# A change to a kernel

A Trainium2 kernel in raw Bass. Each change is traced through the code before it is run; then its result is given, and at the end why.

## The inputs

From the reference program:

~~~python
D_MODEL = 1024
BATCH = 1
SEQ = 256
DEPTH = 2
HEAD_DIM = 64
ROPE_THETA = 10000.0
A_HEADS = 8
A_CONFIGS = ((128, 1), (512, 4), (2048, 16))
B_HEADS = 8
B_KV_HEADS = 2
B_WINDOW = 128
C_HEADS = 8
IDX_HEADS = 8
IDX_DIM = 64
TOPK_MAX = 256
QUERY_BLOCK = 128
BAND_BLOCK = 128
D_FF = 2816
LN_EPS = 1e-5
DN_ALPHA = (2 * DEPTH) ** 0.25
DN_BETA = (8 * DEPTH) ** -0.25
A_W = A_HEADS * HEAD_DIM
B_QW = B_HEADS * HEAD_DIM
B_KW = B_KV_HEADS * HEAD_DIM
C_W = C_HEADS * HEAD_DIM
IN_SIZES = (A_W, A_W, A_W,
            B_QW, B_KW, B_KW,
            C_W, HEAD_DIM, HEAD_DIM,
            IDX_HEADS * IDX_DIM, IDX_DIM, IDX_HEADS,
            D_MODEL, D_MODEL, D_MODEL)
D_IN = sum(IN_SIZES)
D_ATTN = D_MODEL // 2
ATTN_HEADS = D_ATTN // HEAD_DIM
Q_BLOCK = 128
D_CONV = D_MODEL // 4
CONV_K = 3
D_POOL = D_MODEL // 4
POOL_WINDOWS = (2, 4, 8, 16)
POOL_GROUPS = len(POOL_WINDOWS)
POOL_GROUP_DIM = D_POOL // POOL_GROUPS
POOL_OUT_DIM = D_MODEL // POOL_GROUPS
def setup_inputs(seed=0):
    out = dict(first_inputs(seed))
    for name, value in second_inputs(seed + 1).items():
        if name != "x":
            out[name + "_2"] = value
    return out
def setup_inputs(seed=0):
    import zlib
    import numpy as np
    out = dict(_drawn_inputs(seed))
    spreads = {}
    factors = {'sink_b': 8.0, 'q_norm_g_2': 8.0, 'k_norm_g_2': 8.0, 'norm_ffn_g_2': 2.988}
    for name, (base, spread) in spreads.items():
        noise = np.random.default_rng([zlib.crc32(name.encode()), seed]).standard_normal(out[name].shape)
        drawn = base * np.exp(spread * noise) if base else spread * noise
        out[name] = __import__('jax').numpy.asarray(drawn.astype(out[name].dtype))
    for name, factor in factors.items():
        out[name] = (out[name] * factor).astype(out[name].dtype)
    return out
~~~

## The kernel

This version passes the check below. Parts that the changes do not touch are left out, as marked.

~~~python
from contextlib import ExitStack
import numpy as np
import concourse.bass as bass
from concourse import mybir
F32 = mybir.dt.float32
F32R = mybir.dt.float32r
I32 = mybir.dt.int32
ALU = mybir.AluOpType
ACT = mybir.ActivationFunctionType
AX = mybir.AxisListType.X
P = 128
SEQ, DM, LAYERS = 256, 1024, 2
TT = SEQ // P
KT = DM // P
# ... lines 15 to 17 left out
PANEL = 512
FJ = DFF // 256
RING = 3
# ... lines 21 to 30 left out
PHASES = ["ffn", "mix1", "ffn"] * LAYERS + ["mix2", "ffn"] * LAYERS
PH2 = 3 * LAYERS
CHUNKS = {"ffn": 3 * FJ, "mix1": 36, "mix2": 30}
BASE = [sum(CHUNKS[kind] for kind in PHASES[:ph]) for ph in range(len(PHASES) + 1)]
G = [base // RING for base in BASE]
# ... lines 36 to 73 left out
def build_program(nc, d, out):
    with ExitStack() as ctx:
        def sem(name):
            return ctx.enter_context(nc.semaphore(name))
        def sb(name, shape, dt=F32, scope=ctx):
            return scope.enter_context(nc.sbuf_tensor(name, shape, dt))
        def bank(name):
            return ctx.enter_context(nc.psum_tensor(name, [P, PANEL], F32))
        A = [bank("bankA0"), bank("bankA1")]
        O = [bank(f"bankO{i}") for i in range(4)]
        T = [bank("bankT0"), bank("bankT1")]
# ... lines 85 to 88 left out
        with ExitStack() as down:
            hT_hi = sb("hT_hi", [P, 2, SEQ], F32R, scope=down)
            hT_lo = sb("hT_lo", [P, 2, SEQ], F32R, scope=down)
            last_hi = sb("last_hi", [P, 2, SEQ], F32R, scope=down)
            last_lo = sb("last_lo", [P, 2, SEQ], F32R, scope=down)
# ... lines 94 to 117 left out
        oT_hi["A"] = sb("oT_hiA", [P, 4, SEQ], F32R)
        oT_lo["A"] = sb("oT_loA", [P, 4, SEQ], F32R)
        pT = sb("pT", [P, CH])
        w_raw = sb("w_raw", [P, RING, CH])
        x = sb("x", [P, TT, DM])
# ... lines 123 to 133 left out
        qk_var = sb("qk_var", [P, 2, TT, HEADS])
        qk_rstd = sb("qk_rstd", [P, 2, TT, HEADS])
        minus_half = sb("minus_half", [P, 16])
        pos_i = sb("pos_i", [P, TT], I32)
        pos_f = sb("pos_f", [P, TT])
        with ExitStack() as ff:
            gb = sb("gb", [P, 2, DM], scope=ff)
            h_sb = sb("h_sb", [P, 512], scope=ff)
            th_sb = sb("th_sb", [P, 512], scope=ff)
            hn = sb("hn", [P, TT, DM], scope=ff)
            mix_gain = sb("mix_gain", [P, DM], scope=ff)
            spare_hi = sb("spare_hi", [P, CH], F32R, scope=ff)
            spare_lo = sb("spare_lo", [P, CH], F32R, scope=ff)
            own_hi = sb("own_hi", [P, CH], F32R, scope=ff)
            own_lo = sb("own_lo", [P, CH], F32R, scope=ff)
        with ExitStack() as mx:
            q_raw = sb("q_raw", [P, TT, PANEL], scope=mx)
            rope_out = sb("rope_out", [P, TT, PANEL], scope=mx)
            S_sb = sb("S_sb", [P, 6, PANEL], scope=mx)
            merged = S_sb[:, 0:4, :].rearrange("p (t n) c -> p t (n c)", t=TT)
            misc = sb("misc", [P, TT, MISC_W], scope=mx)
            gates = sb("gates", [P, TT, 3 * DM], scope=mx)
            bias_c = sb("bias_c", [P, TT, SEQ], scope=mx)
            max8 = sb("max8", [P, TT, 8], scope=mx)
            nmax = sb("nmax", [P, TT, 3, HEADS], scope=mx)
            rsum = sb("rsum", [P, TT, 3, HEADS], scope=mx)
            rinv = sb("rinv", [P, TT, HEADS], scope=mx)
            sinkm = sb("sinkm", [P, TT, HEADS], scope=mx)
            tmp = sb("tmp", [P, PANEL], scope=mx)
            qb_T = sb("qb_T", [P, 4, SEQ], scope=mx)
            with ExitStack() as first:
                first_hi = sb("first_hi", [P, CH], F32R, scope=first)
                first_lo = sb("first_lo", [P, CH], F32R, scope=first)
            qi_T = sb("qi_T", [P, 4, SEQ], scope=mx)
            qc_T = sb("qc_T", [P, 4, SEQ], scope=mx)
            kx_T = sb("kx_T", [P, 4, SEQ], scope=mx)
            va = sb("va", [P, TT, 512], scope=mx)
            sink = sb("sink", [P, HEADS], scope=mx)
        q2_T, k2_T = qi_T, qc_T
        oT_hi["D"], oT_lo["D"] = oT_hi["B"], oT_lo["B"]
        cx_sb, cb_sb = qb_T[:, 0:2, :], qb_T[:, 2:4, :]
        u_pad = misc[:].rearrange("p t c -> p (t c)")[:, 0:2 * (LAG + SEQ)].rearrange("p (c s) -> p c s", c=2)
        kx_flat = kx_T[:].rearrange("p a b -> p (a b)")
        run_a = kx_flat[:, 0:2 * (LAG + SEQ)].rearrange("p (c s) -> p c s", c=2)
        neg_cT = kx_flat[:, 2 * (LAG + SEQ):2 * (LAG + SEQ) + SEQ]
        window_d = bias_c
        logf_wide = pT[:, 0:2 * P].rearrange("p (t c) -> p t c", t=TT)
        ang = pT[:, 0:TT * HD].rearrange("p (t e) -> p t e", t=TT)
        turns = pT[:, TT * HD:2 * TT * HD].rearrange("p (t e) -> p t e", t=TT)
        relu = pT[:, 0:1024].rearrange("p (b c) -> p b c", b=2)
        qa_T = qi_T
        xT_raw = hn[:].rearrange("p t c -> p (t c)").rearrange("p (k s) -> p k s", k=KT)
        addend = [tmp[:], pT[:, 3 * PANEL:4 * PANEL]]
        consts_loaded = sem("consts_loaded")
        masks_loaded = sem("masks_loaded")
        waits_met = sem("waits_met")
        x_loaded = sem("x_loaded")
        ones_set = sem("ones_set")
# ... lines 192 to 197 stand in the diff
        setup_act = sem("setup_act")
        half_set = sem("half_set")
        raw_loaded = [sem(f"raw_loaded{i}") for i in range(RING)]
        hi_done = sem("hi_done")
        lo_done = sem("lo_done")
        chunk_used = sem("chunk_used")
        x_ready = sem("x_ready")
        xT_psum = sem("xT_psum")
        xT_hi_done = sem("xT_hi_done")
        xT_lo_done = sem("xT_lo_done")
        gu_ready = sem("gu_ready")
        th_ready = sem("th_ready")
        t1_done = sem("t1_done")
        h_ready = sem("h_ready")
        hT_psum = sem("hT_psum")
        hT_hi_done = sem("hT_hi_done")
        hT_lo_done = sem("hT_lo_done")
        acc_ready = sem("acc_ready")
        ln_step = [sem(f"ln_step{tok}") for tok in range(TT)]
        var_ready = sem("var_ready")
        rstd_ready = sem("rstd_ready")
        gb_loaded = sem("gb_loaded")
        stored = sem("stored")
        sink_loaded = sem("sink_loaded")
        rope_step = sem("rope_step")
        rope_done = sem("rope_done")
        acc_step = sem("acc_step")
        smax_step = sem("smax_step")
        sink_exp = sem("sink_exp")
        merge_step = sem("merge_step")
        hn_ready = sem("hn_ready")
        row_sq = [sem(f"row_sq{tok}") for tok in range(TT)]
        gain_loaded = sem("gain_loaded")
        small_loaded = sem("small_loaded")
        scale_loaded = sem("scale_loaded")
        qk_step = sem("qk_step")
        qk_var_ready = sem("qk_var_ready")
        qk_rstd_ready = sem("qk_rstd_ready")
        qk_half = sem("qk_half")
        qk_done = sem("qk_done")
        wf_hi_done = sem("wf_hi_done")
        wf_lo_done = sem("wf_lo_done")
        f_step = sem("f_step")
        f_exp = sem("f_exp")
        conv_step = sem("conv_step")
        conv_hi_done = sem("conv_hi_done")
        conv_lo_done = sem("conv_lo_done")
        pool_step = sem("pool_step")
        pool_made = sem("pool_made")
        pool_hi_done = sem("pool_hi_done")
        pool_lo_done = sem("pool_lo_done")
        scaled = sem("scaled")
        pads_set = sem("pads_set")
        pool_half = sem("pool_half")
        class Mixer:
            def __init__(self, tag, jobs, order, total, last_chunk, ready_no):
                self.ticket = {job: k for k, job in enumerate(jobs)}
                self.uses = [sum(k % 4 == b for k in range(len(jobs))) for b in range(4)]
# ... lines 256 to 285 left out
        def used_count(ph, i):
            return BASE[ph] + i + 1 + RING
        slots, freed_by, in_ring = {}, {}, []
        for ph, kind in enumerate(PHASES):
# ... lines 290 to 301 left out
        def slot(ph, i):
            return slots[ph, i]
        def wait_slot(act, ph, i, used):
            if used is not None:
                act.wait_ge(chunk_used, used)
            elif (ph, i) in freed_by:
                act.wait_ge(chunk_used, freed_by[ph, i])
# ... lines 309 to 316 left out
        def act_split(act, ph, g, i, n=CH, used=None):
            act.wait_ge(raw_loaded[i % RING], loaded(g, i))
            wait_slot(act, ph, i, used)
            act.activation(cut(W_HI[slot(ph, i)], n), cut(w_raw[:, i % RING, :], n), ACT.Copy).then_inc(hi_done, 1)
# ... lines 321 to 326 left out
        def act_part(act, i):
# ... lines 328 to 332 left out
            act.activation(W_HI[slot(0, h)][:, lo:hi], w_raw[:, h, lo:hi], ACT.Copy).then_inc(part_hi if i in EARLY_PARTS else hi_done, 1)
        def dve_part(dve, i):
# ... lines 335 to 339 left out
            dve.tensor_tensor(W_LO[slot(0, h)][:, lo:hi], w_raw[:, h, lo:hi], W_HI[slot(0, h)][:, lo:hi].bitcast(F32),
                              ALU.subtract).then_inc(part_lo if i in EARLY_PARTS else lo_done, 1)
        def dve_split(dve, ph, g, i, n=CH):
            dve.wait_ge(hi_done, chunk_no(g, i))
            dve.tensor_tensor(cut(W_LO[slot(ph, i)], n), cut(w_raw[:, i % RING, :], n), cut(W_HI[slot(ph, i)], n).bitcast(F32),
# ... lines 345 to 349 left out
        def pe_part(pe, at, dst, tok, k0, nk, first, last, hiT, loT, n=PANEL, col=0, pitch=PANEL):
            for t in range(nk):
                c = t * pitch + col
                mm = three(pe, dst[:, 0:n], hiT[:, k0 + t, tok * P:(tok + 1) * P],
                           loT[:, k0 + t, tok * P:(tok + 1) * P],
                           W_HI[at][:, c:c + n], W_LO[at][:, c:c + n],
                           first and t == 0, last and t == nk - 1)
            return mm
        def x_source(ph):
            return (hn, hn_ready, (ph - PH2) * 4) if ph >= PH2 and PHASES[ph] in ("mix2", "ffn") else (x, x_ready, ph * 4)
# ... lines 360 to 368 left out
        def keep_busy(pe, count):
            for i in range(count):
                pe.matmul(O[3][:, :], xT_hi[:, 0, 0:P], xT_hi[:, 0:4, 0:P], start=True, stop=True,
                          skip_group_check=True)
        def next_transposes(pe, ph, half):
            if ph < LAST:
# ... lines 375 to 379 left out
        def pe_start_panel(pe, g, banks, ready):
            for kt in range(KT):
# ... lines 382 to 388 left out
                for tok in range(TT):
                    mm = pe_part(pe, slot(0, h), banks[tok], tok, kt, 1, kt == 0, kt == KT - 1, xT_hi, xT_lo, col=t * PANEL)
                    if tok == 0 and kt == KT - 1:
                        mm.then_inc(ready, 1)
                if t == 3:
                    mm.then_inc(chunk_used, 1)
        def pe_first_panel(pe, ph, g, banks, ready, n=PANEL):
            for tok in range(TT):
                for h in range(2):
                    pe.wait_ge(xT_lo_done, ph * 4 + (2 * tok + h + 1))
                    pe.wait_ge(lo_done, chunk_no(g, h) + RING)
                    pe_part(pe, slot(ph, h), banks[tok], tok, 4 * h, 2, h == 0, False, xT_hi, xT_lo, n)
# ... lines 401 to 404 left out
                    mm = pe_part(pe, slot(ph, h), banks[tok], tok, 4 * h + 2, 2, False, h == 1, xT_hi, xT_lo, n, col=2 * PANEL)
                    if tok == 1:
                        mm.then_inc(chunk_used, 1)
# ... lines 408 to 411 left out
        def act_xT(act, ph, tok, halves=(0, 1)):
# ... lines 413 to 416 left out
        def act_start(act, part):
            act.wait_ge(xT_loaded[part], 16)
            o = (slice(None), slice(2 * part, 2 * part + 2), slice(None))
            act.activation(xT_hi[o], xT_raw[o], ACT.Copy).then_inc(xT_hi_done, 1)
        def dve_start(dve, part):
            dve.wait_ge(xT_hi_done, part + 1)
            o = (slice(None), slice(2 * part, 2 * part + 2), slice(None))
            dve.tensor_tensor(xT_lo[o], xT_raw[o], xT_hi[o].bitcast(F32), ALU.subtract).then_inc(xT_lo_done, 1)
        def dve_xT(dve, ph, tok, halves=(0, 1)):
            for half in halves:
                dve.wait_ge(xT_hi_done, ph * 4 + (2 * tok + half + 1))
                o = (slice(None), slice(4 * half, 4 * half + 4), slice(tok * P, (tok + 1) * P))
                dve.tensor_tensor(xT_lo[o], T[half].rearrange("p (k c) -> p k c", k=4),
                                  xT_hi[o].bitcast(F32), ALU.subtract).then_inc(xT_lo_done, 1)
        def sp_ffn(sp, ph, w_in, w_out, after_first=None):
# ... lines 432 to 453 left out
            if ph < LAST and PHASES[ph + 1] == "mix2":
                sp.wait_ge(x_ready, ph * 4 + 4)
# ... lines 456 to 478 left out
        def pe_ffn(pe, ph):
            g, f = G[ph], FFNS.index(ph)
            def down_half(i, tok, n, first, last, hi, lo):
                return pe_part(pe, slot(ph, i), O[2 * tok + n], tok, 0, 2, first, last, hi, lo, col=n * PANEL, pitch=DM)
            def down(i, tok, first, last, hi, lo):
                for n in range(2):
                    mm = down_half(i, tok, n, first, last, hi, lo)
                return mm
            def gate_up_half(gg, i, h):
                pe.wait_ge(lo_done, chunk_no(gg, i + h) + RING)
                for tok in range(TT):
                    mm = pe_part(pe, slot(ph, i + h), A[tok], tok, 4 * h, 4, h == 0, h == 1, xT_hi, xT_lo)
                    if h == 1 and tok == 0:
                        mm.then_inc(gu_ready, 1)
                mm.then_inc(chunk_used, 2 if i + h == 29 else 1)
# ... lines 494 to 502 left out
                mm.then_inc(hT_psum, 1)
            def hT_made(count):
                pe.wait_ge(hT_lo_done, f * HT_STEPS + count)
            if ph == 0:
                pe_start_panel(pe, g, O[0:2], gu_ready)
            else:
                pe_first_panel(pe, ph, g, O[0:2], gu_ready)
            if ph == 0:
                pe.wait_ge(part_lo, 7)
                for tok in range(TT):
                    pe_part(pe, slot(0, 2), A[tok], tok, 0, 2, True, False, xT_hi, xT_lo)
                pe.wait_ge(lo_done, chunk_no(g, 2) + RING)
                for tok in range(TT):
                    mm = pe_part(pe, slot(0, 2), A[tok], tok, 2, 2, False, False, xT_hi, xT_lo, col=2 * PANEL)
                mm.then_inc(chunk_used, 1)
                pe.wait_ge(consts_loaded, 16)
            else:
                gate_up_half(g, 2, 0)
            h_transposes(0)
            gate_up_half(g, 2, 1)
            hT_made(1)
            pe.wait_ge(lo_done, chunk_no(g, 4) + RING)
            for tok in range(TT):
                mm = down(4, tok, True, False, hT_hi, hT_lo)
            mm.then_inc(chunk_used, 1)
            with pe.Fori(1, FJ - 4) as j:
                h_transposes(j)
                gate_up(g + j, 2)
                hT_made(j + 1)
                pe.wait_ge(lo_done, chunk_no(g + j, 4) + RING)
                for tok in range(TT):
                    mm = down(4, tok, False, False, hT_hi, hT_lo)
                mm.then_inc(chunk_used, 1)
            h_transposes(FJ - 4)
            gate_up(g, 23)
            hT_made(FJ - 3)
            pe.wait_ge(lo_done, chunk_no(g, 25) + RING)
            for tok in range(TT):
                mm = down(25, tok, False, False, hT_hi, hT_lo)
            mm.then_inc(chunk_used, 1)
            h_transposes(FJ - 3)
            gate_up(g, 26)
            hT_made(FJ - 2)
            pe.wait_ge(lo_done, chunk_no(g, 28) + RING)
            down(28, 0, False, False, hT_hi, hT_lo)
            h_transposes(FJ - 2)
            gate_up(g, 29)
            hT_made(FJ - 1)
            h_transposes(FJ - 1, (0,))
            pe.wait_ge(lo_done, chunk_no(g, 31) + RING)
            down(31, 0, False, False, mid_hi, mid_lo)
            h_transposes(FJ - 1, (1,), 1)
            hT_made(FJ)
            pe.wait_ge(lo_done, chunk_no(g, 32) + RING)
            for n in range(2):
                down_half(32, 0, n, False, True, last_hi, last_lo).then_inc(acc_ready, 1)
            down(28, 1, False, False, hT_hi, hT_lo)
            down(31, 1, False, False, mid_hi, mid_lo).then_inc(chunk_used, 1)
            hT_made(FJ + 1)
# ... lines 562 to 568 stand in the diff
        def hT_cols(buf, tok):
            return buf.rearrange("p (k c) -> p k c", k=2)[:, :, tok * P:(tok + 1) * P]
        def act_ffn(act, ph, prefetch, before_last=None):
            g, f = G[ph], FFNS.index(ph)
            def tanh(k, banks, gg, i):
                for tok in range(TT):
                    if tok == 0:
                        act.wait_ge(gu_ready, f * FJ + (k + 1))
                    else:
                        act.wait_ge(chunk_used, chunk_no(gg, i) + RING)
                    if banks is A:
                        act.wait_ge(h_ready, f * H_STEPS + (2 * k + tok - 1))
                    act.activation(th_sb[:, tok * 256:(tok + 1) * 256], banks[tok][:, 0:256], ACT.Tanh,
                                   scale=0.5).then_inc(th_ready, 1)
            def hT(k, dst):
                act.wait_ge(hT_psum, f * HT_STEPS + (k + 1))
                act.activation(dst[:], T[0].rearrange("p (k c) -> p k c", k=2), ACT.Copy).then_inc(hT_hi_done, 1)
            def last_hT(tok):
                act.wait_ge(hT_psum, f * HT_STEPS + (FJ + tok))
                act.activation(last_hi[:, :, tok * P:(tok + 1) * P], hT_cols(T[tok], tok), ACT.Copy).then_inc(hT_hi_done, 1)
            tanh(0, O, g, 1)
            if ph == 0:
                act_split(act, ph, g, 3)
            act_split(act, ph, g, 4)
            hT(0, hT_hi)
            act_split(act, ph, g, 5)
            tanh(1, A, g, 3)
            act_split(act, ph, g, 6)
            hT(1, hT_hi)
            with act.Fori(1, FJ - 4) as j:
                act_split(act, ph, g + j, 4, used=chunk_no(g + j, 4))
                act_split(act, ph, g + j, 5, used=chunk_no(g + j, 5))
                tanh(j + 1, A, g + j, 3)
                act_split(act, ph, g + j, 6, used=chunk_no(g + j, 6))
                hT(j + 1, hT_hi)
            act_split(act, ph, g, 25)
            act_split(act, ph, g, 26)
            tanh(FJ - 3, A, g, 24)
            act_split(act, ph, g, 27)
            hT(FJ - 3, hT_hi)
            if before_last is not None:
                before_last()
            for i in range(28, 31):
                act_split(act, ph, g, i)
            tanh(FJ - 2, A, g, 27)
            act_split(act, ph, g, 31)
            act_split(act, ph, g, 32)
            hT(FJ - 2, mid_hi)
            prefetch(0)
            tanh(FJ - 1, A, g, 30)
            last_hT(0)
            prefetch(1)
            last_hT(1)
        def dve_ffn(dve, ph, h_scale, prefetch, angles=None):
            g, f = G[ph], FFNS.index(ph)
            def step(k, banks):
                for tok in range(TT):
                    n = f * H_STEPS + (2 * k + tok + 1)
                    c = slice(tok * 256, (tok + 1) * 256)
                    dve.wait_ge(th_ready, n)
                    dve.scalar_tensor_tensor(th_sb[:, c], th_sb[:, c], 1.0, banks[tok][:, 0:256], ALU.add,
# ... lines 630 to 637 left out
            def last_hT(tok):
                dve.wait_ge(hT_hi_done, f * HT_STEPS + (FJ + tok))
                c = slice(tok * P, (tok + 1) * P)
                dve.tensor_tensor(last_lo[:, :, c], hT_cols(T[tok], tok), last_hi[:, :, c].bitcast(F32),
# ... lines 642 to 645 left out
            step(0, O)
# ... lines 647 to 680 left out
        FFN_BANKS, MIX_BANKS = [O[0:2], O[2:4]], [[O[0], A[0]], [O[1], A[1]]]
# ... lines 682 to 684 left out
        def wait_bank(dve, ph, tok, n):
            ends = BASE[ph + 1] + RING
            if tok == 0:
                dve.wait_ge(acc_ready, ACC_BEFORE[ph] + n + 1)
            elif n == 1:
                dve.wait_ge(chunk_used, ends)
            elif PHASES[ph] == "ffn":
                dve.wait_ge(acc_ready, ACC_BEFORE[ph] + 3)
            else:
                dve.wait_ge(chunk_used, ends - 1)
        def ln_add(dve, ph, tok, n):
            wait_bank(dve, ph, tok, n)
            xs = x[:, tok, n * PANEL:(n + 1) * PANEL]
            dve.scalar_tensor_tensor(xs, xs, DN_ALPHA, banks_of(ph)[tok][n][:, :], ALU.mult,
                                     ALU.add).then_inc(ln_step[tok], 1)
# ... lines 700 to 705 left out
        def ln_variance(dve, ph, tok):
# ... lines 707 to 709 left out
            dve.tensor_scalar(var_eps[:, tok, 0:1], mean_var[:, tok, 1:2], LN_EPS, None, ALU.add).then_inc(var_ready, 1)
        def ln_apply(dve, ph, tok, rstd_no):
            dve.wait_ge(gb_loaded, ph * 32 + 32)
            for n in range(2):
                c = slice(n * PANEL, (n + 1) * PANEL)
# ... lines 715 to 719 left out
                dve.scalar_tensor_tensor(x[:, tok, c], x[:, tok, c], rstd[:, tok, 0:1], gb[:, 1, c],
                                         ALU.mult, ALU.add).then_inc(x_ready, 1)
# ... lines 722 to 724 left out
        def sp_gain_bias(sp, ph, gain, bias):
            sp.wait_ge(x_ready, ph * 4 + 4)
            sp.dma_start(gb[:, 0, :], gain.partition_broadcast(P)).then_inc(gb_loaded, 16)
            sp.dma_start(gb[:, 1, :], bias.partition_broadcast(P)).then_inc(gb_loaded, 16)
        SMALL = [O[2], O[3], T[0], T[1]]
# ... lines 730 to 751 left out
        def m_banks(i):
            return A if i % 2 == 0 else O[0:2]
# ... lines 754 to 770 left out
        def sp_mix1(sp, ph, l):
# ... lines 772 to 777 left out
            for i, c in enumerate((QI, QC, QB, QA, KA, VA, *(GATES1 + PANEL * q for q in range(6)))):
                for h in range(2):
                    sp_chunk(sp, g, 2 + 2 * i + h, halves(2 + 2 * i + h, w[h, :, :, c:c + PANEL]))
                if i == 1:
                    sp.wait_ge(x_ready, ph * 4 + 4)
# ... lines 783 to 794 left out
        def pe_common(pe, M, ph, l, ml):
# ... lines 796 to 805 left out
            def panel_part(i, h, tok, k0=0, nk=4, n=PANEL):
# ... lines 807 to 811 left out
                mm = pe_part(pe, slot(ph, chunk), m_banks(i)[tok], tok, 4 * h + k0, nk, h == 0 and k0 == 0,
                             h == 1 and k0 + nk == 4, xT_hi, xT_lo, n, col=k0 * PANEL)
                if k0 + nk == 4:
                    if tok == 1:
                        mm.then_inc(chunk_used, 1)
# ... lines 817 to 850 left out
            def branch_tile(i, n, tok):
                ch = M.last_chunk(i)
                pe.wait_ge(M.m_free[i % 2][tok], l * M.m_uses[i % 2] + i // 2)
                return pe_part(pe, slot(ph, ch), m_banks(i)[tok], tok, 0, 4, True, True, oT_hi[n], oT_lo[n])
            def branch(i, n, half, between=None):
# ... lines 856 to 861 left out
                branch_tile(i, n, 1).then_inc(chunk_used, 1)
# ... lines 863 to 869 left out
            def out_product(n, chunk, tok):
# ... lines 871 to 876 left out
                mm = pe_part(pe, slot(ph, chunk), m_banks(par)[tok], tok, 0, 4, True, False, xT_hi, xT_lo)
                if tok == 1:
                    mm.then_inc(chunk_used, 1)
            def out_products(chunk):
                def end(tok, n):
                    if tok == 0:
                        pe.wait_ge(lo_done, chunk_no(g, chunk + 2 + n) + RING)
                    mm = pe_part(pe, slot(ph, chunk + 2 + n), m_banks(M.total + n)[tok], tok, 4, 4, False, True, xT_hi, xT_lo)
                    mm.then_inc(chunk_used if tok == 1 else acc_ready, 1)
# ... lines 886 to 900 left out
        def pe_mix1(pe, ph, l):
# ... lines 902 to 912 left out
            def scores(kind, n, pairs):
                for first in pairs:
# ... lines 915 to 917 left out
                    for at in range(len(evens)):
                        for parity, (b, dst) in enumerate(pair):
                            h = evens[at] + parity
                            half = slice(64 * parity, 64 * parity + 64)
# ... lines 922 to 987 left out
        def act_common(act, M, ph, l):
# ... lines 989 to 993 left out
            def panel_wait(i, tok):
                if (i, tok) in M.ready_no:
                    act.wait_ge(M.panel_ready, l * M.panels + M.ready_no[i, tok])
                else:
                    act.wait_ge(chunk_used, chunk_no(g, M.last_chunk(i)) + RING)
# ... lines 999 to 1086 left out
            exps("A")
# ... lines 1088 to 1104 left out
        def pool_sums(pool, M, l, ml, panels):
            s = 0
            for i, half in panels:
                for tok in range(TT):
# ... lines 1109 to 1112 left out
                    pool.tensor_tensor(m, m, addend[tok], ALU.add).then_inc(merge_step, 1)
                    s += 1
        def pool_mix1(pool, l):
            M = M1
            n = 0
            for r in range(ROPES):
                for tok in range(TT):
# ... lines 1120 to 1144 left out
                    for o in outs[:-1]:
                        pool.tensor_tensor(o, outs[-1], t, ALU.add).then_inc(rope_step, 1)
# ... lines 1147 to 1149 left out
                    pool.tensor_tensor(outs[-1], outs[-1], t, ALU.add).then_inc(rope_done, 1)
# ... lines 1151 to 1155 left out
        def dve_common(dve, M, ph, l, ml):
# ... lines 1157 to 1164 left out
            def panel_wait(i, tok):
                if (i, tok) in M.ready_no:
                    dve.wait_ge(M.panel_ready, l * M.panels + M.ready_no[i, tok])
                else:
                    dve.wait_ge(chunk_used, chunk_no(g, M.last_chunk(i)) + RING)
            def normalise(n):
                i = M.order.index(n)
                for tile in range(TT):
                    dve.wait_ge(M.exp_done, l * M.attn + (i * 6 + (2 if tile == 0 else 6)))
                    r = rsum[:, tile, i, :]
                    if n == "B":
                        dve.wait_ge(sink_exp, l * 2 + (tile + 1))
                        dve.tensor_tensor(r, r, sinkm[:, tile, :], ALU.add).then_inc(M.rinv_step, 1)
# ... lines 1178 to 1187 left out
            def o_split(n):
                for tok in range(TT):
                    b, src, _ = M.small(("oT", n, tok))
                    dve.wait_ge(M.split_hi, l * M.splits + (M.order.index(n) * 2 + tok + 1))
                    o = (slice(None), slice(None), slice(tok * P, (tok + 1) * P))
                    dve.tensor_tensor(oT_lo[n][o], src.rearrange("p (k c) -> p k c", k=4),
                                      oT_hi[n][o].bitcast(F32), ALU.subtract).then_inc(M.w_free[b], 1)
            def merge(i, gate, half, sums, toks=range(TT)):
                for tok in toks:
                    panel_wait(i, tok)
                    c = gate * DM + half * PANEL
# ... lines 1199 to 1201 left out
                    dve.scalar_tensor_tensor(m if sums is None else addend[tok], gates[:, tok, c:c + PANEL], 1.0,
                                             m_banks(i)[tok][:, :], ALU.add, ALU.mult).then_inc(M.m_free[i % 2][tok], 1)
            def merged_lo(half, toks=range(TT)):
                for tok in toks:
                    b, src, _ = M.small(("mT", half, tok))
                    dve.wait_ge(M.split_hi, l * M.splits + (M.splits - 4 + half * 2 + tok + 1))
                    o = (slice(None), slice(4 * half, 4 * half + 4), slice(tok * P, (tok + 1) * P))
# ... lines 1209 to 1211 left out
        def dve_mix1(dve, ph, l, prefetch):
# ... lines 1213 to 1227 left out
            def index_sums():
                for u, (tile, heads) in enumerate(UNITS):
# ... lines 1230 to 1235 left out
                    for at, h in enumerate(heads):
# ... lines 1237 to 1239 left out
                        stepped(dve.scalar_tensor_tensor(acc, relu[:, u % 2, at * keys:(at + 1) * keys],
                                                         misc[:, tile, 448 + h:449 + h], base, ALU.mult, ALU.add))
# ... lines 1242 to 1257 left out
            def chosen():
# ... lines 1259 to 1262 left out
                for tile in range(TT):
                    s = tile_scores(tile)
                    stepped_before(1)
                    stepped(dve.tensor_tensor(s, s, causal[:, SEQ - P * (tile + 1):SEQ], ALU.add))
            def logits(n, between={}):
# ... lines 1268 to 1270 left out
                for u, (tile, heads) in enumerate(UNITS):
# ... lines 1272 to 1278 left out
                    dve.scalar_tensor_tensor(s, src.rearrange("p (h k) -> p h k", k=keys), SCALE,
                                             m.unsqueeze(1).broadcast_to([P, len(heads), keys]),
                                             ALU.mult, ALU.add).then_inc(M.w_free[b], 1)
# ... lines 1282 to 1284 left out
                    if n == "B":
# ... lines 1286 to 1291 left out
                        if u in (1, 5):
                            dve.wait_ge(M.smax, l * M.attn + (u + 1))
                            dve.tensor_tensor(sinkm[:, tile, :], nmax[:, tile, i, :], sink[:],
                                              ALU.add).then_inc(smax_step, 1)
# ... lines 1296 to 1341 left out
        def act_head(act, ph, tok):
            for n in range(2):
                act.wait_ge(x_ready, ph * 4 + 2 * tok + n + 1)
                c = slice(n * PANEL, (n + 1) * PANEL)
                act.activation(hn[:, tok, c], x[:, tok, c], ACT.Square, scale=DM ** -0.5,
                               accum_out=sum_sq[:, tok, n:n + 1]).then_inc(row_sq[tok], 1)
        def head_variance(dve, ph, tok):
            dve.wait_ge(row_sq[tok], (ph - PH2) * 2 + 2)
            dve.scalar_tensor_tensor(var_eps[:, tok, 0:1], sum_sq[:, tok, 0:1], RMS_EPS, sum_sq[:, tok, 1:2], ALU.add,
                                     ALU.add).then_inc(var_ready, 1)
        def head_apply(dve, ph, tok, gain, rstd_no):
# ... lines 1353 to 1355 left out
            for n in range(2):
                c = slice(n * PANEL, (n + 1) * PANEL)
                dve.scalar_tensor_tensor(hn[:, tok, c], x[:, tok, c], rstd[:, tok, 0:1], gain[:, c],
                                         ALU.mult, ALU.mult).then_inc(hn_ready, 1)
        def dve_tail(dve, ph, tok, n):
            wait_bank(dve, ph, tok, n)
            xs = x[:, tok, n * PANEL:(n + 1) * PANEL]
            dve.tensor_tensor(xs, xs, banks_of(ph)[tok][n][:, :], ALU.add).then_inc(x_ready, 1)
        def sp_mix2(sp, ph, l):
# ... lines 1365 to 1372 left out
            sp.wait_ge(x_ready, ph * 4 + 4)
# ... lines 1374 to 1403 left out
        def pe_mix2(pe, ph, l):
# ... lines 1405 to 1416 left out
            def panel_and_forget(i):
                b, dst = take(("f",))
                pe.wait_ge(wf_lo_done, l + 1)
                for h in range(2):
                    for tok in range(TT):
                        for t in range(4):
                            panel_part(i, h, tok, t, 1)
                            kt, c, tokens = 4 * h + t, 2 * tok * HEADS, slice(tok * P, (tok + 1) * P)
# ... lines 1425 to 1440 left out
            def channel_panel(i, halves=(0, 1)):
                for h in halves:
                    pe.wait_ge(lo_done, chunk_no(g, 2 * i + h) + RING)
                    for q in range(4):
# ... lines 1445 to 1447 left out
                        for t in range(4):
                            c = t * PANEL + q * P
                            s = slot(ph, 2 * i + h)
# ... lines 1451 to 1454 left out
                    mm.then_inc(chunk_used, 1)
            def pool_product():
                pe.wait_ge(lo_done, chunk_no(g, POOL_CHUNK) + RING)
                pe.wait_ge(pool_lo_done, l + 1)
                for i in (9, 10):
                    half = slice(64 * (i - 9), 64 * (i - 9) + 64)
                    for tok in range(TT):
                        pe.wait_ge(M.m_free[i % 2][tok], l * M.m_uses[i % 2] + i // 2)
                        for c in range(2):
                            tokens = slice(tok * P, (tok + 1) * P)
                            s = slot(ph, POOL_CHUNK)
# ... lines 1466 to 1468 left out
                        mm.then_inc(*((M.panel_ready, 1) if i == 9 or tok == 0 else (chunk_used, 1)))
            def conv_product():
                pe.wait_ge(lo_done, chunk_no(g, CONV_CHUNK) + RING)
                pe.wait_ge(conv_lo_done, l + 1)
                for i in (11, 12):
                    for tok in range(TT):
                        pe.wait_ge(M.m_free[i % 2][tok], l * M.m_uses[i % 2] + i // 2)
                        mm = pe_part(pe, slot(ph, CONV_CHUNK), m_banks(i)[tok], tok, 0, 2, True, True, conv_hi, conv_lo,
                                     col=(i - 11) * PANEL, pitch=DM)
                        mm.then_inc(*((M.panel_ready, 1) if i == 11 or tok == 0 else (chunk_used, 1)))
            def scores(pairs):
                for first in pairs:
# ... lines 1481 to 1483 left out
                    for at in range(len(evens)):
                        c = slice(at * keys, (at + 1) * keys)
                        for parity, (b, dst) in enumerate(pair):
                            half = slice(64 * parity, 64 * parity + 64)
                            pe.matmul(dst[:, c], q2_T[half, evens[at] // 2, tile * P:(tile + 1) * P],
                                      k2_T[half, evens[at] // 2, 0:keys], start=True, stop=False)
                        for parity, (b, dst) in enumerate(pair):
                            half = slice(64 * parity, 64 * parity + 64)
# ... lines 1492 to 1590 left out
        def pool_mix2(pool, ph, l):
# ... lines 1592 to 1623 left out
            stepped(pool.tensor_tensor(run_a[:, :, 1:], u_pad[:, :, 1:], u_pad[:, :, 0:end - 1], ALU.add))
            stepped(pool.tensor_tensor(run_b[:, :, 3:], run_a[:, :, 3:], run_a[:, :, 1:end - 2], ALU.add))
            low, high = slice(0, 64), slice(64, 128)
            stepped(pool.tensor_tensor(window_d[low, 0, :], run_a[low, 0, LAG:], inv_count[low, 0, :], ALU.mult))
            stepped(pool.tensor_tensor(window_d[high, 0, :], run_b[high, 0, LAG:], inv_count[high, 0, :], ALU.mult))
            stepped(pool.tensor_tensor(run_a[:, 1, 7:], run_b[:, 1, 7:], run_b[:, 1, 3:end - 4], ALU.add))
            stepped(pool.tensor_tensor(window_d[low, 1, :], run_a[low, 1, LAG:], inv_count[low, 1, :], ALU.mult))
            stepped(pool.tensor_tensor(run_b[high, 1, 15:], run_a[high, 1, 15:], run_a[high, 1, 7:end - 8], ALU.add))
# ... lines 1632 to 1645 left out
        def dve_mix2(dve, ph, l, prefetch):
# ... lines 1647 to 1650 left out
            def mean_squares(r):
                for tok in range(TT):
                    dve.wait_ge(M.m_free[r % 2][tok], l * M.m_uses[r % 2] + 1)
                    v = qk_var[:, r, tok, :]
                    dve.tensor_reduce(v, S_sb[:, 2 * r + tok, :].rearrange("p (h e) -> p h e", e=HD), AX,
                                      ALU.add).then_inc(qk_step, 1)
                    dve.wait_ge(qk_step, l * 4 + (2 * r + tok + 1))
                    dve.tensor_scalar(v, v, 1.0 / HD, RMS_EPS, ALU.mult, ALU.add).then_inc(qk_var_ready, 1)
# ... lines 1659 to 1667 left out
            def log_forget():
# ... lines 1669 to 1671 left out
                dve.tensor_tensor(z, parts[:, :, 0, :], bias.unsqueeze(1).broadcast_to([P, TT, HEADS]),
                                  ALU.add).then_inc(f_step, 1)
                dve.wait_ge(f_step, l * F_STEPS + 1)
                dve.tensor_tensor(z, z, parts[:, :, 1, :], ALU.add).then_inc(M.w_free[b], 1)
# ... lines 1676 to 1680 left out
                dve.tensor_scalar(e, e, 1.0, None, ALU.add).then_inc(f_step, 1)
# ... lines 1682 to 1691 left out
            def logits():
                for u, (tile, heads) in enumerate(UNITS):
                    b, src = ready(("score", "D", u))
                    keys = P * (tile + 1)
                    for at, h in enumerate(heads):
                        ins = dve.scalar_tensor_tensor(S_sb[:, u, at * keys:(at + 1) * keys], src[:, at * keys:(at + 1) * keys],
                                                       forget[:, 3, tile, h:h + 1], causal[:, SEQ - keys:SEQ],
                                                       ALU.add, ALU.add)
# ... lines 1700 to 1703 left out
            def convolve():
# ... lines 1705 to 1713 left out
                for j in range(4):
                    for c in range(2):
# ... lines 1716 to 1719 left out
                        elif j < 3:
                            ins = dve.scalar_tensor_tensor(y[c], z_pad[:, c, j:j + SEQ], conv_taps[:, c, j:j + 1], y[c],
                                                           ALU.mult, ALU.add)
# ... lines 1723 to 1726 left out
            def pool_merge(i):
                def groups(ap):
                    return ap.rearrange("p (a b c) -> p a b c", a=2, b=2)[:, :, i - 9, :]
                for tok in range(TT):
                    panel_wait(i, tok)
                    dve.scalar_tensor_tensor(groups(merged[:, tok, :]), groups(gates[:, tok, 2 * DM:3 * DM]), 1.0,
                                             m_banks(i)[tok].rearrange("p (a c) -> p a c", a=2),
                                             ALU.add, ALU.mult).then_inc(M.m_free[i % 2][tok], 1)
# ... lines 1735 to 1783 left out
        def reduce_turns(dve, scale, no):
            link(dve, dve.tensor_scalar(turns, ang, float(1 / (2 * np.pi * scale)), None, ALU.mult), no + 1)
            link(dve, dve.tensor_scalar(turns, turns, MAGIC, None, ALU.add), no + 2)
            link(dve, dve.tensor_scalar(turns, turns, -MAGIC, None, ALU.add), no + 3)
            for k, part in enumerate(two_pi_parts()):
                link(dve, dve.scalar_tensor_tensor(ang, turns, -part * scale, ang, ALU.mult, ALU.add), no + 4 + k)
# ... lines 1790 to 1796 left out
        def dve_angles_end(dve):
# ... lines 1798 to 1801 left out
            dve.tensor_scalar(turns, turns, float(np.pi / 2), None, ALU.add).then_inc(setup, 1)
# ... lines 1803 to 1811 left out
        LAST = len(PHASES) - 1
# ... lines 1813 to 1816 left out
        def act_first_split(act, ph, h):
            if ph <= LAST:
                act_split(act, ph, G[ph], h, MISC_W if PHASES[ph] == "mix1" else CH)
        def dve_first_split(dve, ph, h):
            if ph <= LAST:
# ... lines 1822 to 1836 left out
            ln_sum(dve, ph - 1, 1, 0)
            dve_xT(dve, ph, 0, (0,))
            ln_sum(dve, ph - 1, 1, 1)
            ln_variance(dve, ph - 1, 1)
            dve_xT(dve, ph, 0, (1,))
            ln_apply(dve, ph - 1, 1, ph * 2)
            dve_xT(dve, ph, 1)
        def dve_entry_both(dve, ph):
            ln_sum(dve, ph - 1, 0, 0)
            ln_sum(dve, ph - 1, 0, 1)
            ln_variance(dve, ph - 1, 0)
            ln_apply(dve, ph - 1, 0, ph * 2 - 1)
            head_variance(dve, ph, 0)
            ln_add(dve, ph - 1, 1, 0)
            head_apply(dve, ph, 0, mix_gain, ph * 2)
            ln_stats(dve, ph - 1, 1, 0)
            dve_xT(dve, ph, 0, (0,))
            ln_sum(dve, ph - 1, 1, 1)
            dve_xT(dve, ph, 0, (1,))
            ln_variance(dve, ph - 1, 1)
            ln_apply(dve, ph - 1, 1, ph * 2 + 1)
            head_variance(dve, ph, 1)
            head_apply(dve, ph, 1, mix_gain, ph * 2 + 2)
            dve_xT(dve, ph, 1)
        def dve_entry_summed(dve, ph):
            gain = mix_gain if PHASES[ph] == "mix2" else gb[:, 0, :]
            dve_tail(dve, ph - 1, 0, 0)
            dve_tail(dve, ph - 1, 0, 1)
            head_variance(dve, ph, 0)
            head_apply(dve, ph, 0, gain, ph * 2 + 1)
            if PHASES[ph] == "ffn":
                dve_first_split(dve, ph, 1)
            dve_tail(dve, ph - 1, 1, 0)
            dve_xT(dve, ph, 0, (0,))
            dve_tail(dve, ph - 1, 1, 1)
            dve_xT(dve, ph, 0, (1,))
            head_variance(dve, ph, 1)
            head_apply(dve, ph, 1, gain, ph * 2 + 2)
            dve_xT(dve, ph, 1)
        block = ctx.enter_context(nc.Block())
        @block.sync
        def _(sp):
            def load_piece(part):
                o = (slice(None), slice(2 * part, 2 * part + 2), slice(None))
                sp.dma_start(xT_raw[o], d["c_xT"][o]).then_inc(xT_loaded[part], 16)
            def first_loads(raw, w):
                for h in range(2):
                    for t in range(4):
                        if t % 2 == 0 and (h or t):
                            load_piece(2 * h + t // 2)
                        sp.dma_start(raw[h][:, t, :, :], w[h][:, t, :, :]).then_inc(
                            part_loaded[3 * h + t] if t < 3 else raw_loaded[h], 16)
                for t in range(4):
                    sp.dma_start(raw[2][:, t, :, :], w[2][:, t, :, :]).then_inc(part_loaded[6] if t < 2 else raw_loaded[2], 16)
            for ph, kind in enumerate(PHASES):
                if kind == "ffn":
                    sp_ffn(sp, ph, *ffn_weights(ph), first_loads if ph == 0 else None)
                elif kind == "mix1":
# ... lines 1895 to 1906 stand in the diff
            pe.sem_inc(xT_psum, 4)
            pe.wait_ge(ones_set, 1)
            idle_products(pe, 12)
            for ph, kind in enumerate(PHASES):
                if kind == "ffn":
                    pe_ffn(pe, ph)
                elif kind == "mix1":
                    pe_mix1(pe, ph, ph // 3)
                else:
                    pe_mix2(pe, ph, (ph - PH2) // 2)
        @block.scalar
        def _(act):
            act.dma_start(xT_raw[:, 0:2, :], d["c_xT"][:, 0:2, :]).then_inc(xT_loaded[0], 16)
            for h in range(2):
                act.sem_inc(raw_loaded[h], 16)
            for part in range(4):
                act_start(act, part)
                act_part(act, 2 * part)
                act_part(act, 2 * part + 1)
                if part == 1:
                    act.dma_start(wide[:, 0:P + HD], d["c_wide"][:, 0:P + HD]).then_inc(consts_loaded, 16)
            act_part(act, 8)
            act_part(act, 9)
            for ph, kind in enumerate(PHASES):
                def prefetch(h, ph=ph):
                    act_first_split(act, ph + 1, h)
                if kind == "ffn":
                    act_ffn(act, ph, prefetch, (lambda: act_tables(act)) if ph == 0 else None)
                else:
                    if kind == "mix1":
                        act_mix1(act, ph, ph // 3, prefetch)
                    else:
# ... lines 1939 to 1944 stand in the diff
            dve.memset(hT_hi.rearrange("p k c -> p (k c)").bitcast(F32), 1.0).then_inc(ones_set, 1)
            for part in range(4):
                dve_start(dve, part)
                dve_part(dve, 2 * part)
                dve_part(dve, 2 * part + 1)
            dve_part(dve, 8)
            dve_part(dve, 9)
            for ph, kind in enumerate(PHASES):
                def prefetch(h, ph=ph):
                    dve_first_split(dve, ph + 1, h)
                if kind == "ffn":
                    dve_ffn(dve, ph, 0.25 if ph < PH2 else 0.5, prefetch, (dve_angles, dve_angles_end) if ph == 0 else None)
                else:
                    if kind == "mix1":
                        dve_mix1(dve, ph, ph // 3, prefetch)
                    else:
                        dve_mix2(dve, ph, (ph - PH2) // 2, prefetch)
                if ph == 0:
                    dve.wait_ge(x_ready, 4)
                if ph + 1 < PH2:
                    dve_entry_normed(dve, ph + 1)
                elif ph + 1 == PH2:
# ... lines 1967 to 1975 stand in the diff
            pool.wait_ge(x_loaded, 16 * TT)
            pool.sem_inc(x_ready, 4)
            pool.wait_ge(half_set, 1)
            pool.wait_ge(setup_act, 3)
            for ph, kind in enumerate(PHASES):
                if ph == PH2:
                    for tok in range(TT):
                        pool_rstd(pool, ph * 2 + 2 * tok - 1, tok)
                        pool_rstd(pool, ph * 2 + 2 * tok, tok)
                elif ph:
                    for tok in range(TT):
                        pool_rstd(pool, (ph - 1) * 2 + tok + 1 if ph < PH2 else ph * 2 + tok + 1, tok)
                if kind == "mix1":
                    pool_mix1(pool, ph // 3)
                elif kind == "mix2":
                    pool_mix2(pool, ph, (ph - PH2) // 2)
INPUTS = ("x", "positions", "w_in", "sink_b", "w_br_a", "w_br_b", "w_br_c", "w_out", "ffn1_in", "ffn1_out",
          "ffn2_in", "ffn2_out", "ln_g", "ln_b", "norm_mix_g_2", "w_in_2", "forget_b_2", "q_norm_g_2",
          "k_norm_g_2", "w_attn_out_2", "conv_w_2", "w_conv_out_2", "pool_w_2", "pool_scale_2", "w_o_2",
          "norm_ffn_g_2", "w_ffn_in_2", "w_ffn_out_2")
def kernel(**inputs):
    import concourse.bacc as _bacc
    from concourse.bass_utils import run_bass_kernel_spmd as _run
    nc = _bacc.Bacc("TRN2", target_bir_lowering=False, num_devices=1, dynamic_dma_scratch_size=1024)
    arrays, d = {}, {}
    for name, value in [(name, inputs[name]) for name in INPUTS] + list(shape_constants().items()) + [("c_xT", transposed_input(inputs["x"]))] + [
            ("c_narrow", narrow_columns(inputs["w_in"]))]:
        a = np.ascontiguousarray(value)
        arrays[f"in_{name}_dram"] = a
        d[name] = nc.dram_tensor(f"in_{name}_dram", a.shape, mybir.dt.from_np(a.dtype), kind="ExternalInput").ap()
    out = nc.dram_tensor("out_0_dram", (1, SEQ, DM), F32, kind="ExternalOutput").ap()
    build_program(nc, d, out)
    r = _run(nc, [arrays], core_ids=[0])
    return r.results[0]["out_0_dram"]
~~~

## The check

Each version is built for the chip and then run in the instruction-level simulator with its race detector on. The run must end, and the outputs must be finite and agree with the reference within bounds. A version can fail by a data race, a semaphore race, a deadlock, NaN or inf, wrong values, a read of memory that it has not written, or a refusal by the build. The simulator fills memory that was never written with NaN and refuses most reads of bytes that still belong to an earlier tile. The race detector takes semaphore waits and drains, with what follows from them, as order. Queue order serves between TensorE's matmuls and transposes, except in the row-tile case below; on another engine it does not order a compute instruction's write after an earlier compute instruction's read, whatever the distance. It also counts as data races, when nothing orders them, two engines on one PSUM bank and 32-partition quadrant, reads included; two matmuls from different row tiles of one tiling mode into one bank and quadrant; and two Pool instructions in which different Q7 cores both read or both write the same 16 partitions, the cores being counted from each operand's start partition. A wait on an engine's compute instruction covers its earlier compute instructions. Most reads of SBUF or PSUM bytes last written under another tensor's name are refused, padding included.

## Change 1, to the kernel above

~~~diff
--- before.py
+++ after.py
@@ -192,6 +192,8 @@
         xT_loaded = [sem(f"xT_loaded{part}") for part in range(4)]
         part_loaded = [sem(f"part_loaded{i}") for i in range(7)]
         part_hi = sem("part_hi")
+        quarter_ready = sem("quarter_ready")
+        last_sums = sem("last_sums")
         part_lo = sem("part_lo")
         pos_loaded = sem("pos_loaded")
         setup = sem("setup")
@@ -562,7 +564,13 @@
             down_half(32, 1, 0, False, True, last_hi, last_lo).then_inc(acc_ready, 1)
             if ph + 1 != PH2:
                 next_transposes(pe, ph, 0)
-            down_half(32, 1, 1, False, True, last_hi, last_lo).then_inc(chunk_used, 1)
+            if ph == LAST:
+                for bank, c in ((O[3], 0), (A[0], PANEL // 2)):
+                    mm = pe_part(pe, slot(ph, 32), bank, 1, 0, 2, c > 0, True, last_hi, last_lo, PANEL // 2,
+                                 col=PANEL + c, pitch=DM)
+                    mm.then_inc(chunk_used if c else quarter_ready, 1)
+            else:
+                down_half(32, 1, 1, False, True, last_hi, last_lo).then_inc(chunk_used, 1)
             if ph + 1 == PH2:
                 next_transposes(pe, ph, 0)
             next_transposes(pe, ph, 1)
@@ -1895,12 +1903,14 @@
                     sp_mix1(sp, ph, ph // 3)
                 else:
                     sp_mix2(sp, ph, (ph - PH2) // 2)
-            for tok in range(TT):
-                for n in range(2):
-                    c = slice(n * PANEL, (n + 1) * PANEL)
-                    sp.wait_ge(x_ready, (LAST + 1) * 4 + 2 * tok + n + 1)
-                    sp.dma_start(out[0, tok * P:(tok + 1) * P, c], x[:, tok, c]).then_inc(stored, 16)
-            sp.wait_ge(stored, 16 * 2 * TT)
+            for tok, n in ((0, 0), (0, 1), (1, 0)):
+                c = slice(n * PANEL, (n + 1) * PANEL)
+                sp.wait_ge(x_ready, (LAST + 1) * 4 + 2 * tok + n + 1)
+                sp.dma_start(out[0, tok * P:(tok + 1) * P, c], x[:, tok, c]).then_inc(stored, 16)
+            c = slice(DM - PANEL // 2, DM)
+            sp.wait_ge(last_sums, 2)
+            sp.dma_start(out[0, P:2 * P, c], x[:, 1, c]).then_inc(stored, 16)
+            sp.wait_ge(stored, 16 * 5)
         @block.tensor
         def _(pe):
             pe.sem_inc(chunk_used, RING)
@@ -1939,6 +1949,9 @@
                         act_mix2(act, ph, (ph - PH2) // 2, prefetch)
                 if ph < LAST:
                     act_entry(act, ph + 1)
+            c = slice(PANEL, DM - PANEL // 2)
+            act.wait_ge(last_sums, 1)
+            act.dma_start(out[0, P:2 * P, c], x[:, 1, c]).then_inc(stored, 16)
         @block.vector
         def _(dve):
             dve.sem_inc(lo_done, RING)
@@ -1967,9 +1980,15 @@
                     dve_entry_both(dve, ph + 1)
                 elif ph < LAST:
                     dve_entry_summed(dve, ph + 1)
-            for tok in range(TT):
-                for n in range(2):
-                    dve_tail(dve, LAST, tok, n)
+            for tok, n in ((0, 0), (0, 1), (1, 0)):
+                dve_tail(dve, LAST, tok, n)
+            dve.wait_ge(quarter_ready, 1)
+            xs = x[:, 1, PANEL:DM]
+            dve.tensor_tensor(xs, xs, O[3][:, :], ALU.add).then_inc(last_sums, 1)
+            dve.wait_ge(last_sums, 1)
+            dve.wait_ge(chunk_used, BASE[LAST + 1] + RING)
+            xs = x[:, 1, DM - PANEL // 2:DM]
+            dve.tensor_tensor(xs, xs, A[0][:, 0:PANEL // 2], ALU.add).then_inc(last_sums, 1)
         @block.gpsimd
         def _(pool):
             pool.memset(minus_half[:], -0.5).then_inc(half_set, 1)
~~~

### Trace

1. The diff, hunk by hunk.
- Hunk 1 adds two semaphores, `quarter_ready` and `last_sums`.
- Hunk 2, in `pe_ffn`: at `ph == LAST` the last down product of token tile 1, half 1 (512 columns into `O[3]`) becomes two 256-column products, into `O[3][:, 0:256]` and `A[0][:, 0:256]`. They increment `quarter_ready` and `chunk_used`. Other phases keep the old line.
- Hunk 3, SP: three stores gated by `x_ready`, a fourth of `x[:, 1, 768:1024]` gated by `last_sums` 2, and a final wait of `stored` at 80.
- Hunk 4, ACT: a store of `x[:, 1, 512:768]` after `last_sums` 1.
- Hunk 5, DVE: three `dve_tail` calls, then an add of all of `O[3]`, then an add of `A[0][:, 0:256]`.

2. Arguments and scope in hunk 2. The signature is `pe_part(pe, at, dst, tok, k0, nk, first, last, hiT, loT, n, col, pitch)`, and the call gives tok 1, k0 0, nk 2, first `c > 0`, last True, n 256, pitch 1024.
- For c = 0 the weight columns are 512:768 at t = 0 and 1536:1792 at t = 1.
- For c = 256 they are 768:1024 and 1792:2048. The old call (`n * PANEL` with n = 1, pitch DM) read 512:1024 and 1536:2048, so the two halves cover exactly the old range and stay inside it.
- `dst[:, 0:n]` is columns 0:256 of each bank. The loop name `bank` is local to `pe_ffn`, and no printed line there calls the outer `bank()`. `LAST` is assigned before the block bodies that call `pe_ffn`.

3. Arithmetic. `O[3]` holds the sum of chunks 4 to 31 over all 512 columns. The c = 0 product has `first` False, so chunk 32 accumulates on columns 0:256. Columns 256:512 keep the partial sum. The c = 256 product starts afresh in `A[0]`, with start only at t = 0. DVE adds `O[3][:, :]` to x columns 512:1024, then `A[0][:, 0:256]` to 768:1024. Columns 512:768 get the full sum, and 768:1024 get the partial sum plus chunk 32's share. The addition order changes in fp32 only.

4. Does the fresh start clear accumulation bits still needed? By the Trainium skill's PSUM page, `first_mm` clears the whole 2 KiB bank over the quadrants written, and only that bank. The bank is `A[0]`. Its last group was the final gate/up panel, ended by `gate_up(g, 29)`. `O[3]` is a separate bank tensor, so its partial sum is not disturbed, and its own product carries no start.

5. Has everyone finished with `A[0]` when PE writes it? The last readers are `tanh(FJ - 1, A, g, 30)` on ACT and the DVE step for the same panel. The tanh increments `th_ready`; DVE waits on it and multiplies by `banks[tok][:, 0:256]`. The rest of the step and the wait inside `h_transposes` are left out. PE issues `h_transposes(FJ - 1, (0,))`, then `hT_made(FJ)` and later `hT_made(FJ + 1)`, both ahead of the new product. `hT_made(FJ)` waits for `hT_lo_done`, which descends through `hT_hi_done` and `hT_psum` from a transpose of tile 0's finished h. That h is formed from both column halves of `A[0]`, so both engines' reads precede it. PE does not write `A[0]` between those reads and the new product in the printed lines. The chain orders it, subject to the omitted `h_ready` wait that the h data itself requires.

6. Can PE and DVE meet in one bank? The first DVE add waits for `quarter_ready` 1, placed on the last matmul of the c = 0 product. After it PE writes only `A[0]`; `next_transposes` opens with `if ph < LAST`, and `ph + 1 == PH2` is false at LAST. `O[3]` is therefore quiet while DVE reads it, and the concurrent write goes to another bank. The second add waits for `chunk_used` at `BASE[LAST + 1] + RING`. The c = 256 product increments `chunk_used` once, exactly as the removed line did, so that total is reached by the last matmul and no earlier.
The three `dve_tail` calls read `O[0]`, `O[1]` and `O[2]`. For tile 1, half 0, `wait_bank` uses `acc_ready` at `ACC_BEFORE[ph] + 3`, whose increment stands unchanged just above the hunk.

7. Is a DVE read of `O[3][:, 256:512]` legal although the stop flag came only on columns 0:256? The Trainium skill's PSUM page says that `last_mm` has no observable effect, and that a synchronised read of a partial sum in the middle of a group is allowed. The data were written by matmuls earlier on PE's queue, which `quarter_ready` covers. Whether a group check objects is not shown by any printed line; `skip_group_check` in `keep_busy` shows only that such a check exists. This stays a residual risk, not a finding.

8. DVE on x. The first add reads and writes x columns 512:1024; the second reads and writes 768:1024, a same-engine read after write. The skill's VectorE page warns that the DRAIN does not protect that case. Between them stands `dve.wait_ge(last_sums, 1)` on the first add's completion, so it is ordered. Each add has one PSUM input and one SBUF input, all F32, with equal widths: 512 against 512 and 256 against 256. One PSUM tensor input is the permitted number.

9. Stores and counts. `last_sums` is raised only by DVE, to 1 and then to 2, the second ordered after the first by the wait. ACT's wait at 1 and SP's at 2 each have one possible increment to meet them.
- ACT's store reads 512:768, which the second add does not touch, so the DMA may run beside it.
- SP's fourth store reads 768:1024 after `last_sums` 2. `c = slice(DM - PANEL // 2, DM)` is 768:1024, ACT's slice is 512:768, and `out` is covered by the five stores without overlap.
- `stored` gets 3 + 1 increments of 16 from SP and one from ACT: 80, which equals `16 * 5`. Waiting only for the complete total leaves no ambiguity between two DMAs sharing a semaphore.

10. The removed `x_ready` increment. The last `dve_tail` gave `(LAST + 1) * 4 + 4`. The only printed wait for that value was the removed SP store; the new loop's highest is `+ 3`, supplied by tile 1, half 0. In `sp_ffn` the printed wait requires `ph < LAST`.

11. Deadlock. ACT reaches its wait after its loop and holds nothing that DVE needs. PE does not wait on `last_sums`. DVE waits on `quarter_ready`, which PE raises before its last product. There is no cycle. A DMA from ACT is HWDGE and is legal; the kernel already issues some there.

12. Weighing. No fault was found. The riskiest new access is PE's start in `A[0]`, closed by `hT_made(FJ)` and `hT_made(FJ + 1)`, which follow from the h built out of that bank. Next is the read of `O[3]`'s unstopped half, ordered by `dve.wait_ge(quarter_ready, 1)`. The forecast is that the version passes.

Verdict before the run: it passes the check (chance of passing: 88 in 100).

### Result

The version passed the check. It also gave the right result on a Trainium2 chip.

## Why change 1 passed

A near version failed with a data race:

~~~text
PsumBankConflict: PSUM bank conflict (core 0): DVE READ(bankO3) and the earlier PE WRITE(bankO3) both use PSUM bank 5, partitions 0-31, and nothing orders them: the earlier instruction is PE instruction #9392 and engine DVE is only synchronized with PE instructions through #9386.
Prior Instruction I-9482 :  PE Matmult out=[dt.float32@bankO3_set+256:[[512, 128], [1, 256]]] in=[dt.float32r@w_hi_set+5888:[[8192, 128], [1, 256]], dt.float32r@last_lo_set+384:[[512, 128], [1, 128]]] start_tensor_calc=False stop_tensor_calc=True tile_size=(128, 128) tile_position=(0, 0)  update:S[chunk_used]++1
[cut]
~~~

From that version to this one:

~~~diff
--- before.py
+++ after.py
@@ -566,8 +566,8 @@
                 next_transposes(pe, ph, 0)
             if ph == LAST:
-                for c in (0, PANEL // 2):
-                    mm = pe_part(pe, slot(ph, 32), O[3][:, c:c + PANEL // 2], 1, 0, 2, False, True, last_hi, last_lo,
-                                 PANEL // 2, col=PANEL + c, pitch=DM)
-                    mm.then_inc(quarter_ready if c == 0 else chunk_used, 1)
+                for bank, c in ((O[3], 0), (A[0], PANEL // 2)):
+                    mm = pe_part(pe, slot(ph, 32), bank, 1, 0, 2, c > 0, True, last_hi, last_lo, PANEL // 2,
+                                 col=PANEL + c, pitch=DM)
+                    mm.then_inc(chunk_used if c else quarter_ready, 1)
             else:
                 down_half(32, 1, 1, False, True, last_hi, last_lo).then_inc(chunk_used, 1)
@@ -1983,12 +1983,11 @@
             for tok, n in ((0, 0), (0, 1), (1, 0)):
                 dve_tail(dve, LAST, tok, n)
-            for quarter in range(2):
-                if quarter == 0:
-                    dve.wait_ge(quarter_ready, 1)
-                else:
-                    dve.wait_ge(chunk_used, BASE[LAST + 1] + RING)
-                c = quarter * (PANEL // 2)
-                xs = x[:, 1, PANEL + c:PANEL + c + PANEL // 2]
-                dve.tensor_tensor(xs, xs, O[3][:, c:c + PANEL // 2], ALU.add).then_inc(last_sums, 1)
+            dve.wait_ge(quarter_ready, 1)
+            xs = x[:, 1, PANEL:DM]
+            dve.tensor_tensor(xs, xs, O[3][:, :], ALU.add).then_inc(last_sums, 1)
+            dve.wait_ge(last_sums, 1)
+            dve.wait_ge(chunk_used, BASE[LAST + 1] + RING)
+            xs = x[:, 1, DM - PANEL // 2:DM]
+            dve.tensor_tensor(xs, xs, A[0][:, 0:PANEL // 2], ALU.add).then_inc(last_sums, 1)
         @block.gpsimd
         def _(pool):
~~~

The weak spot is DVE reading one piece of the last sum while PE still writes the next. The deciding rule, in the message and in the Trainium skill's PSUM page, is that two engines conflict by bank and 32-partition quadrant, even on disjoint columns.

The near version put both products in `O[3]`. DVE waited for `quarter_ready` 1 and read columns 0:256 while PE wrote the other half. The message names that write: `bankO3_set+256`, instruction #9392, updating `chunk_used`, with DVE synchronised only through #9386. The gap of 6 likely is one whole product, so #9386 likely is the last matmul of the first half.

Here `for bank, c in ((O[3], 0), (A[0], PANEL // 2))` sends the second product to another bank. After `quarter_ready`, PE has no further write to `O[3]`, so DVE may read all 512 columns. The partial sum in 256:512 is added to x then, and chunk 32's share follows from `A[0]` after the `chunk_used` wait. The fresh start (`c > 0`) clears only bits of `A[0]`. Earlier readers of `A[0]` are finished through `hT_made(FJ)`, since that h is built from the bank. `dve.wait_ge(last_sums, 1)` orders the two overlapping adds on x. The version passed in the simulator, and the chip run was also right.

The trace in hindsight. The forecast was right. Step 6 decided it: after `quarter_ready` PE writes only `A[0]`, which is exactly what the near version lacked. Step 5 supplied the other half, that the bank's earlier readers are done. Recounted: five stores of 16 give 80, the column ranges 512:768 and 768:1024 meet without overlap, and the highest remaining printed end wait is `+ 3`. Step 5 leaned on the left-out waits inside `h_transposes` and the rest of the DVE step. The doubt in step 7, whether reading the half of `O[3]` outside the stopping product is accepted, is settled: build and simulator accept it, and the chip's result was right.

To carry over. When a final PSUM product is split so that another engine can start early, check that the piece still being written lies in a different bank or quadrant from the piece being read, and that the borrowed bank's earlier readers are finished.
